# A change to a kernel

A Trainium2 kernel in raw Bass. Each change is traced through the code before it is run; then its result is given, and at the end why.

## The inputs

From the reference program:

~~~python
D_MODEL = 1024
BATCH = 1
SEQ = 256
DEPTH = 1
CHUNK = 64
N_MEM = 256
EPS = 1e-6
SB_HEADS = 8
SB_HEAD_DIM = 64
SB_WIDTH = SB_HEADS * SB_HEAD_DIM
SB_Q_BLOCK = 128
GDN_HEADS = 4
GDN_HEAD_DIM = 128
GDN_WIDTH = GDN_HEADS * GDN_HEAD_DIM
CONV_WIDTH = 4
X_HEADS = 4
X_HEAD_DIM = D_MODEL // X_HEADS
PEER_HEADS = 8
PEER_KEYS = 128
PEER_EXPERTS = PEER_KEYS * PEER_KEYS
PEER_TOPK = 16
PEER_QDIM = 256
PEER_TOKEN_BLOCK = 128
IN_SPLIT_SIZES = (SB_WIDTH, SB_WIDTH, SB_WIDTH, GDN_WIDTH, GDN_WIDTH, GDN_WIDTH, GDN_WIDTH,
                  GDN_HEADS, GDN_HEADS, D_MODEL, D_MODEL)
IN_COLS = 3 * SB_WIDTH + 4 * GDN_WIDTH + 2 * GDN_HEADS + 2 * D_MODEL
GLA_HEADS = 4
GLA_DK = 128
GLA_DV = 128
GLA_LOWRANK = 16
GLA_TAU = 16.0
GLA_QK = GLA_HEADS * GLA_DK
GLA_V = GLA_HEADS * GLA_DV
SGU_GROUPS = 4
SGU_GROUP_DIM = 128
SGU_BLOCK = 128
SGU_W = SGU_GROUPS * SGU_GROUP_DIM
PEER_DKEY = 256
PEER_NKEYS = 128
PEER_EXPERTS_2 = PEER_NKEYS * PEER_NKEYS
def setup_inputs(seed=0):
    out = dict(first_inputs(seed))
    for name, value in second_inputs(seed + 1).items():
        if name != "x":
            out[name + "_2"] = value
    return out
def setup_inputs(seed=0):
    import zlib
    import numpy as np
    out = dict(_drawn_inputs(seed))
    spreads = {}
    factors = {'g_cross': 3.327,
     'g_mem': 2.79,
     'gla_norm_g_2': 67.424,
     'sgu_ln_g_2': 154.462,
     'sgu_ln_b_2': 156.218,
     'sgu_b_2': 74.261,
     'g_peer': 3.065,
     'norm2_g_2': 21.175}
    for name, (base, spread) in spreads.items():
        noise = np.random.default_rng([zlib.crc32(name.encode()), seed]).standard_normal(out[name].shape)
        drawn = base * np.exp(spread * noise) if base else spread * noise
        out[name] = __import__('jax').numpy.asarray(drawn.astype(out[name].dtype))
    for name, factor in factors.items():
        out[name] = (out[name] * factor).astype(out[name].dtype)
    return out
~~~

## The kernel

This version passes the check below. Parts that the changes do not touch are left out, as marked.

~~~python
import itertools
from contextlib import ExitStack
import concourse.bass as bass
from concourse import mybir
ALU = mybir.AluOpType
ACT = mybir.ActivationFunctionType
AX = mybir.AxisListType
F32 = mybir.dt.float32
F32R = mybir.dt.float32r
I32 = mybir.dt.int32
U32 = mybir.dt.uint32
P = 128
S = 256
NT = S // P
D = 1024
KD = D // P
BANK = 512
BANKS = 8
# ... lines 19 to 24 left out
GH, GD = 4, 128
GW = GH * GD
TAPS = 4
XH, XD = 4, 256
NM = 256
PH, TOPK, NK = 8, 16, 128
LOWRANK = 16
GLA_TAU = 16.0
RAW, SPLIT, PARTS = 4, 2, 2
UNIT_COLS = 2 * P
UNIT = KD * UNIT_COLS
CHUNKS = 8
GAIN_SLOTS = 2
TK_STEPS, TK_PARTS, TK_SHIFTED = 27, 8, 18
RING, VRING = 8, 20
QSTEPS = PH + 2
EARLY, TK_EARLY = 8, 17
U_AHEAD = 6
# ... lines 43 to 48 stand in the diff
class Signal:
    def __init__(self, sem):
        self.sem, self.base, self.n = sem, 0, 0
    def up(self, by=1):
        self.n += by
        return by
    def at(self, k):
        return self.base + k
class Core:
    def __init__(self, nc, ctx):
        self.nc, self.ctx, self.signals, self.names = nc, ctx, {}, {}
        self.units, self.loaded, self.load_limit, self.query_slot, self.repeated = [], 0, 0, 0, set()
        self.used_at, self.high_parts, self.low_parts, self.reloads = {}, 0, 0, 0
        self.gains, self.gains_loaded, self.gains_used = [], 0, 0
        self.ps = ctx.enter_context(nc.psum_tensor("ps", [P, BANKS, BANK], F32))
# ... lines 64 to 66 left out
        return self.signals[name]
    def sb(self, name, shape, dt=F32, ctx=None, side=None):
# ... lines 69 to 76 stand in the diff
    def end_stage(self):
        for s in self.signals.values():
            s.base = s.n
    def load_gains(self, sp, ahead=GAIN_SLOTS):
        while self.gains_loaded < min(len(self.gains), self.gains_used + ahead):
            k = self.gains_loaded
            sig = self.named(f"gain_in{k % GAIN_SLOTS}")
            sp.dma_start(self.gain[:, k % GAIN_SLOTS, :],
                         self.gains[k].partition_broadcast(P)).then_inc(sig.sem, sig.up(16))
            self.gains_loaded += 1
    def sqrt_table(self):
        sig = self.named("sqrt_table")
        self.nc.scalar.activation(self.unread[:, :], self.ones[:, 0:1], ACT.Sqrt).then_inc(sig.sem, sig.up())
    def add_units(self, w, c0, cols, width=UNIT_COLS):
        kt = w.shape[0] // P
# ... lines 92 to 104 left out
        kt, cols = self.units[m][1:]
# ... lines 106 to 109 left out
        while self.loaded in self.repeated:
# ... lines 111 to 114 left out
        view, kt, _cols = self.units[m]
        sig = self.named(f"weights_in{m % RAW}")
# ... lines 117 to 130 left out
        sig = self.query_in(p)
# ... lines 132 to 141 left out
    def high(self, act, upto):
        while self.high_parts < upto:
            m, b = divmod(self.high_parts, PARTS)
            if b == 0:
                act.wait_ge(self.named(f"weights_in{m % RAW}").sem, 16 * self.loads_of(m))
                if m >= SPLIT:
                    act.wait_ge(self.named("projected").sem, self.used_at[m - SPLIT])
            self.nc.scalar.activation(self.part(self.w_hi, m, b), self.raw_part(m, b),
                                      ACT.Copy).then_inc(self.named("weights_high").sem, 1)
            self.high_parts += 1
    def low(self, v, upto):
        while self.low_parts < upto:
            m, b = divmod(self.low_parts, PARTS)
            v.wait_ge(self.named("weights_high").sem, self.low_parts + 1)
            self.nc.vector.tensor_tensor(self.part(self.w_lo, m, b), self.raw_part(m, b), self.part(self.w_hi, m, b).bitcast(F32),
                                         ALU.subtract).then_inc(self.named("weights_low").sem, 1)
            self.low_parts += 1
    def split_weights(self, m):
        kt, cols = self.units[m][1:]
        return tuple(t[:, m % SPLIT, 0:kt * cols].rearrange("p (k n) -> p k n", k=kt) for t in (self.w_hi, self.w_lo))
class Filler:
    def __init__(self, K, src, units, dsts):
        self.K, self.src, self.units, self.dsts = K, src, units, dsts
        self.out = K.named("filled")
        self.out_base, self.chunk, self.evacuations = self.out.n, 0, 0
        done = K.named("projected")
# ... lines 168 to 170 left out
        K = self.K
        ps, mm = K.ps, K.nc.tensor.matmul
        done = K.named("projected")
        for _n in range(min(chunks, CHUNKS * len(self.units) - self.chunk)):
# ... lines 175 to 196 left out
        self.K, self.src, self.units, self.dst = K, src, units, dst
        self.out, self.done = K.named("evacuated_vec"), K.named("projected")
        self.base, self.chunk, self.added = self.done.n, 0, 0
# ... lines 200 to 202 left out
        K = self.K
        for _n in range(min(chunks, KD * len(self.units) - self.chunk)):
# ... lines 205 to 217 left out
    def add(self, v):
        u = self.added
        c = self.units[u][1]
        v.wait_ge(self.done.sem, self.base + u + 1)
        self.K.nc.vector.tensor_tensor(self.dst[:, 1, c:c + UNIT_COLS], self.K.ps[:, 6 + u % 2, 0:UNIT_COLS], self.dst[:, 1, c:c + UNIT_COLS],
                                       ALU.add).then_inc(self.out.sem, self.out.up())
        self.added += 1
class Setup:
    def __init__(self, K, A):
        self.K, self.A = K, A
# ... lines 228 to 234 left out
    def keep(self, ap, pattern, base, channel, op=ALU.is_ge, fillv=0.0):
        self.K.nc.gpsimd.wait_ge(self.chk.sem, self.chk.n)
        self.K.nc.gpsimd.affine_select(out=ap, in_=ap, compare_op=op, fill=fillv, base=base, pattern=pattern,
                                       channel_multiplier=channel).then_inc(self.chk.sem, self.chk.up())
    def first(self):
        K, A, nc = self.K, self.A, self.K.nc
# ... lines 241 to 256 left out
    def loads(self, sp):
        K, A = self.K, self.A
# ... lines 259 to 270 left out
        for _n in range(1, RAW):
            K.load_unit(sp)
    def transposes(self, pe):
        K, nc, ps = self.K, self.K.nc, self.K.ps
# ... lines 275 to 280 left out
        K, nc, ps = self.K, self.K.nc, self.K.ps
# ... lines 282 to 286 left out
        K, sig = self.K, self.K.named("gate_exp")
# ... lines 288 to 290 left out
        K, chk, fill, keep, g = self.K, self.chk, self.fill, self.keep, self.K.nc.gpsimd
# ... lines 292 to 328 left out
def cols_jobs(K, units, src, dst, op, engine, arg=None, scale=1.0):
    out, c = [], 0
    for n in units:
        cols = K.units[n][2]
        for off in range(0, cols, UNIT_COLS):
            k = min(2, (cols - off) // P)
            d, a = dst, arg
            if len(dst.shape) == 3:
                d = dst[:, c:c + k, :]
                a = arg[:, c:c + k, :] if arg is not None else None
            out.append(("T", n, src, off, P, k, d, op, engine, a, scale))
            c += k
    return out
NORM_JOBS = [("N", None, None, 0, 0, 0, None, None, "V", None, 1.0)] * 2 * NT
def rows_jobs(K, units, src, dst, op, engine, scale=1.0, tiles=NT):
    out, c = [], 0
    for n in units:
        cols = K.units[n][2]
        out.append(("R", n, src, 0, cols, tiles, dst[:, 0:tiles, c:c + cols], op, engine, None, scale))
# ... lines 348 to 354 stand in the diff
        "projected", "evacuated_act", "evacuated_vec", "evacuation_step", "weights_low",
        "operand_high", "operand_low", "conv_padded", "conv_taps", "conv_silu", "gate_sigmoid"))
    sq_act, sq_vec, std, inv, normed, t_act = (K.named(n) for n in (
        "mean_square_act", "mean_square_vec", "std", "inv_std", "normed", "transposed_act"))
    small = ExitStack()
    if norm:
        n_src, n_rows, n_pair, n_at, n_waits, norm_arrived = norm
# ... lines 362 to 365 left out
    units_of = [j for j, job in enumerate(jobs) if job[0] != "N"]
    def evacuated(eng, upto):
# ... lines 368 to 385 stand in the diff
        @block.sync
        def _(sp):
            if setup:
# ... lines 389 to 393 left out
            if queries:
                wq, rows, ahead = queries
# ... lines 396 to 400 left out
                sp.wait_ge(wlo.sem, PARTS * last_unit)
# ... lines 402 to 405 left out
        def _(pool):
            if conv:
                nc.gpsimd.memset(conv[0][:, :, 0:TAPS - 1], 0.0).then_inc(padded.sem, padded.up())
            if setup:
                setup.constants(pool)
# ... lines 411 to 416 stand in the diff
                    pe.wait_ge(setup.params_out.sem, setup.params_out.at(2))
                if kind == "N":
                    T, half = divmod(n_jobs.index(j), 2)
# ... lines 420 to 426 stand in the diff
                if setup and j == n_waits:
                    setup.transposes(pe)
                if norm and j == n_waits:
                    evacuated(pe, n_jobs[-1] + 1)
                kt = K.units[n][1]
                hi, lo = K.split_weights(n)
                x_hi, x_lo = src
# ... lines 434 to 439 stand in the diff
                        pe.wait_ge(s_lo.sem, s_lo.at(split_waits[j, i]))
# ... lines 441 to 450 stand in the diff
        def _(act):
            def operand(upto):
                for s in range(s_hi.n - s_hi.base, len(splits)):
                    src, x_hi, x_lo, needs = splits[s]
                    if needs > upto:
                        break
                    if needs:
# ... lines 458 to 464 stand in the diff
                if norm and n_at and j == n_at[0]:
                    if norm_arrived:
                        act.wait_ge(norm_arrived.sem, 16)
                    for T in range(1 if both else NT):
                        nc.scalar.activation(K.XN[:, T, :], n_src[:, T, :], ACT.Square, scale=float(D) ** -0.5,
                                             accum_out=ss[:, T:T + 1]).then_inc(sq_act.sem, sq_act.up())
                    act.wait_ge(sq_act.sem, sq_act.n)
# ... lines 472 to 489 stand in the diff
                    i = conv[2].index(j - 2)
# ... lines 491 to 498 left out
        def _(v):
# ... lines 500 to 507 left out
            def convolve(c0):
                raw, cv = conv[0], conv[1]
                v.wait_ge(setup.params_out.sem, setup.params_out.at(1))
                v.wait_ge(padded.sem, padded.at(1))
                evacuated(v, 2 * NT + c0 // 2 + 1)
                for j in range(TAPS):
                    for c in range(c0, c0 + 2):
# ... lines 515 to 518 left out
                        else:
                            v.wait_ge(taps.sem, taps.n - 1)
                            nc.vector.scalar_tensor_tensor(out=cv[:, c, :], in0=raw[:, c, j:j + S], scalar=tap,
# ... lines 522 to 528 stand in the diff
                        if norm_arrived:
                            v.wait_ge(norm_arrived.sem, 16)
# ... lines 531 to 536 left out
                    v.wait_ge(K.named(f"gain_in{n_slot}").sem, 16 * n_load)
                    v.wait_ge(inv.sem, inv.at(1))
# ... lines 539 to 556 stand in the diff
                        nc.vector.tensor_tensor(dst, bank(j), dst, ALU.add).then_inc(e_vec.sem, e_vec.up())
                    elif op == "mul":
                        nc.vector.tensor_tensor(dst, bank(j), dst, ALU.mult).then_inc(e_vec.sem, e_vec.up())
                    else:
# ... lines 561 to 564 left out
                        v.wait_ge(e_vec.sem, e_vec.n)
                        nc.vector.tensor_tensor(dst, dst, arg, ALU.add).then_inc(e_vec.sem, e_vec.up())
# ... lines 567 to 573 left out
def stage_stick_breaking(K, qT, kT, v_rows, o_pair, fill):
    nc = K.nc
    ps = K.ps
    G = 4
    NG = SB_HEADS // G
    A, R = G * S, G * (S + P)
# ... lines 580 to 709 left out
    ps = K.ps
# ... lines 711 to 713 left out
        def sb(name, shape, dt=F32):
            return K.sb("gd_" + name, shape, dt, ctx)
# ... lines 716 to 722 left out
        last = fill.units[-1]
# ... lines 724 to 728 left out
        X_, XT, ZT = (sb(n, [P, NT, GH, CH]) for n in ("X", "XT", "ZT"))
# ... lines 730 to 1141 left out
    ps = K.ps
# ... lines 1143 to 1213 left out
            def low(h):
                v.wait_ge(o_out.sem, o_out.at(h + 1))
                ve.tensor_tensor(o_pair[1][:, 2 * h:2 * h + 2, :], ps[:, 4 + h % 2, :].rearrange("p (c s) -> p c s", s=S),
                                 o_pair[0][:, 2 * h:2 * h + 2, :].bitcast(F32), ALU.subtract).then_inc(o_low.sem, o_low.up())
# ... lines 1218 to 1260 left out
def stage_gla_sgu(K, qT, kr, vr, rT, alT, suT, sv, ya_pair, yb_pair, fill):
    nc = K.nc
    ps = K.ps
# ... lines 1264 to 1269 left out
    with ExitStack() as ctx, nc.Block() as block:
        def sb(name, shape, dt=F32):
            return K.sb("gl_" + name, shape, dt, ctx)
# ... lines 1273 to 1275 left out
        St = sb("S", [P, NCH, GH, P])
# ... lines 1277 to 1393 left out
        def _(act):
# ... lines 1395 to 1419 left out
            ac.activation(yaT[:, :, :], o, ACT.Copy).then_inc(o_out.sem, o_out.up())
# ... lines 1421 to 1424 left out
            ac.activation(sq[:, :, :], ps[:, 3:5, :].rearrange("p b (h s) -> p (b h) s", s=S), ACT.Ln,
                          scale=1.0 / GD, bias=K.eps[:, 0:1]).then_inc(on_sd.sem, on_sd.up())
            act.wait_ge(on_sd.sem, on_sd.at(1))
            ac.activation(sq[:, :, :], sq[:, :, :], ACT.Exp, scale=-0.5).then_inc(on_sd.sem, on_sd.up())
            for n, (y, pair) in enumerate(((ybT, yb_pair), (yaT, ya_pair))):
                act.wait_ge(y_made.sem, y_made.at(1 + n))
                ac.activation(pair[0][:, :, :], y[:, :, :], ACT.Copy).then_inc(y_high.sem, y_high.up())
            fill.evacuate(act, ACT.Sigmoid)
# ... lines 1433 to 1439 stand in the diff
    HEADS = NT * PH
    ROWS = HEADS * TOPK
    PER_T = PH * TOPK
    FIRST_LAST = ROWS - TOPK
    nb = -(-nkeys // 4)
    sq_act, std, inv, normed, t_ps, t_act, t_vec = (sg(n) for n in (
# ... lines 1446 to 1448 left out
    q_ps, wlo = sg("heads_out_psum"), sg("weights_low")
    u_used, pe_used, vec_used = sg("u_used"), sg("v_used_pe"), sg("v_used_vec")
    u_in = [sg(f"u_in{g}") for g in range(RING)]
    v_in = [sg(f"v_in{g}") for g in range(VRING)]
# ... lines 1453 to 1455 left out
    with ExitStack() as ctx, nc.Block() as block:
        def sb(name, shape, dt=F32):
            return K.sb("ex_" + name, shape, dt, ctx)
        more_rows = sb("v", [P, VRING - RING, D])
        scores = sb("scores", [P, NT, 2 * PH * NK])
        idx = sb("idx", [P, NT, PH * TOPK], I32)
# ... lines 1462 to 1472 left out
        ub = K.wring.rearrange("p a b -> p (a b)").rearrange("p (r d) -> p r d", d=D)
        first_row = 2 * K.query_slot
# ... lines 1475 to 1486 left out
        def square(act, T, k):
# ... lines 1488 to 1491 left out
            else:
                act.wait_ge(normed.sem, normed.at(NT + q))
# ... lines 1494 to 1497 left out
        def scaled(v, T, k):
# ... lines 1499 to 1505 left out
            nc.vector.scalar_tensor_tensor(out=rows_out[:, T, :], in0=rows_in[:, T, :], scalar=tiv[:, q:q + 1],
# ... lines 1507 to 1513 stand in the diff
        free = [(n + RING) % (VRING - RING) for n in range(VRING - RING)]
# ... lines 1515 to 1522 stand in the diff
            return slots[:j].count(slots[j])
        def u_arrived(v, i):
            sig, n = (v_in[i], 1) if i < RING else (u_in[i % RING], i // RING)
            v.wait_ge(sig.sem, sig.at(16 * n))
# ... lines 1527 to 1534 left out
        def on_vector(j):
# ... lines 1536 to 1543 stand in the diff
            for p in queries[1]:
                if p in (2, 3):
                    sp.wait_ge(wlo.sem, PARTS * (second.units[p][0] + 1))
# ... lines 1547 to 1549 left out
            sp.wait_ge(normed.sem, normed.at(NT))
            K.gains_used += 1
            K.load_gains(sp)
            if out is not None:
                for T in range(NT):
                    sp.wait_ge(normed.sem, normed.at(NT + T + 1))
                    sp.dma_start(out[T * P:(T + 1) * P, :], K.XN[:, T, :]).then_inc(stored.sem, stored.up(16))
# ... lines 1557 to 1564 stand in the diff
            ve = nc.vector
            def top_k(g, part):
                T, h = divmod(g, PH)
                hs = scores[:, T, h * 2 * NK:(h + 1) * 2 * NK].rearrange("p (a n) -> p a n", a=2)
                def after(n):
# ... lines 1570 to 1685 left out
            def weigh(g):
                v.wait_ge(g_exp.sem, g_exp.at(g + 1))
                ve.reciprocal(ginv[:, g % 2:g % 2 + 1], gsum[:, g % 2:g % 2 + 1]).then_inc(g_inv.sem, 1)
                if g >= 2:
                    v.wait_ge(dia.sem, dia.at(TOPK * (g - 1)))
# ... lines 1691 to 1693 left out
                                        in1=gate[:, g % 2, :], op0=ALU.mult, op1=ALU.mult).then_inc(wts.sem, 1)
            def add_tokens(T):
# ... lines 1696 to 1701 stand in the diff
            second.add(v)
            columns(0)
            K.low(v, PARTS * (second.units[3][0] + 1))
# ... lines 1705 to 1715 left out
            for g in range(HEADS):
                for s in range(TOPK):
# ... lines 1718 to 1723 left out
                    ve.scalar_tensor_tensor(out=uj[i % 2], in0=u_row(i), scalar=1.0, in1=tokens(g // PH),
                                            op0=ALU.mult, op1=ALU.mult, accum_out=hidden[:, g % 2, s:s + 1]).then_inc(u_used.sem, 1)
# ... lines 1726 to 1737 left out
            weigh(HEADS - 1)
# ... lines 1739 to 1744 stand in the diff
                ve.scalar_tensor_tensor(out=K.X[:, NT - 1, :], in0=value_slot(v_slot(j)), scalar=weight[:, (HEADS - 1) % 2, s:s + 1],
                                        in1=K.X[:, NT - 1, :], op0=ALU.mult, op1=ALU.add).then_inc(vec_used.sem, 1)
            v.wait_ge(vec_used.sem, vec_used.at(len(LAST_VEC)))
# ... lines 1748 to 1753 stand in the diff
                _p, t0, t1 = step(k)
# ... lines 1755 to 1757 left out
                nc.scalar.activation(qT[:, k % 2, :, t0 * P:t1 * P],
                                     ps[:, query_bank(k), :].rearrange("p (c t) -> p c t", c=2)[:, :, t0 * P:t1 * P],
                                     ACT.Copy).then_inc(q_out.sem, 1)
            def scored(k):
                p, t0, t1 = step(k)
                act.wait_ge(s_ps.sem, s_ps.at(k + 1))
                nc.scalar.activation(scores[:, t0:t1, 2 * p * NK:2 * (p + 1) * NK],
                                     ps[:, 2 + k % 2, :].rearrange("p (t c) -> p t c", t=NT)[:, t0:t1, :],
                                     ACT.Copy).then_inc(s_out.sem, 1)
# ... lines 1767 to 1811 left out
            for g in range(HEADS):
# ... lines 1813 to 1815 left out
                for s in range(TOPK):
# ... lines 1817 to 1826 left out
                    if n >= DIAGS:
                        act.wait_ge(pe_used.sem, pe_used.at(n - DIAGS + 1))
                    nc.scalar.activation(diag[:, n % DIAGS, :], K.ident[:, :], ACT.Copy,
                                         scale=weight[:, g % 2, s:s + 1]).then_inc(dia.sem, 1)
                for k in range(after):
                    if g == PH + 2 + 2 * k:
# ... lines 1833 to 1841 stand in the diff
                g, s = divmod(i, TOPK)
                if i == EARLY or s == 0:
                    pool.wait_ge(picked.sem, picked.at(g + 2 if i else 1))
                sig = u_in[i % RING]
                if i < RING:
                    sig = v_in[i]
                elif i < 2 * RING:
                    home_free(pool, (i - RING) // 2)
                else:
                    pool.wait_ge(u_used.sem, u_used.at(i - RING + 1))
                nc.gpsimd.indirect_dma_start(u_row(i), None, table_u, bass.IndirectOffsetOnAxis(
# ... lines 1853 to 1866 stand in the diff
            j = 0
            for i in range(U_AHEAD, ROWS):
                if i not in LEAD_GROWS and i < ROWS - TOPK or i % 2:
# ... lines 1870 to 1875 left out
        def _(pe):
# ... lines 1877 to 1904 left out
            def keys(b):
                if b == 0:
                    pe.wait_ge(sk_dma.sem, sk_dma.at(0))
                elif b == 1:
                    pe.wait_ge(second.out.sem, second.out.at(len(second.units)))
# ... lines 1910 to 1914 left out
            def columns(T):
                pe.wait_ge(normed.sem, normed.at(T + 1))
                if T:
                    pe.wait_ge(sk_out.sem, sk_out.at(nb))
                for half in range(2):
                    for k in range(4):
# ... lines 1921 to 1926 stand in the diff
            second.matmuls(pe, 2)
            query(0)
            second.matmuls(pe, 2)
# ... lines 1930 to 1941 left out
            for j in range(ROWS):
                if on_vector(j):
                    continue
# ... lines 1945 to 1950 stand in the diff
                    pe.wait_ge(s_out.sem, s_out.at(QSTEPS))
                ends = j == PER_T - 1 or n == ROWS - len(LAST_VEC) - 1
                for c in range(2):
                    last = mm(ps[:, 2 * T + c, :], diag[:, n % DIAGS, :], value_slot(v_slot(j))[:, c * BANK:(c + 1) * BANK],
                              start=j % PER_T == 0, stop=ends)
# ... lines 1956 to 1961 stand in the diff
                        (q_ps, QSTEPS), (q_out, QSTEPS), (s_ps, QSTEPS), (s_out, QSTEPS)):
# ... lines 1963 to 1970 stand in the diff
    K.end_stage()
def program(nc, A, out):
    with ExitStack() as root:
        K = Core(nc, root)
        sb = K.sb
        K.X = sb("X", [P, NT, D])
        K.XN = sb("XN", [P, NT, D])
        K.wring = sb("wring", [P, RAW, UNIT])
        K.gain = sb("gain", [P, GAIN_SLOTS, D])
        K.ident, K.ones, K.neg_ones, K.neg_tri, K.upper, K.lower, K.same = (
            sb(name, [P, P]) for name in ("ident", "ones", "neg_ones", "neg_tri", "upper", "lower", "same"))
        K.in_chunk = sb("in_chunk", [P, 2, P])
        K.id64, K.up64, K.low64 = (sb(name, [P, CH]) for name in ("id64", "up64", "low64"))
        K.level64 = sb("level64", [P, len(LEVELS), CH])
        K.eps, K.unread = sb("eps", [P, 1]), sb("unread", [P, 1])
        K.iota16i, K.iota16 = sb("iota16i", [P, TOPK], I32), sb("iota16", [P, TOPK])
        K.NPROW = TAPS * 3 * GH + 1 + GH
        K.prow, K.pcol = sb("prow", [64, P]), sb("pcol", [P, 64])
        K.gdn_gain = K.pcol[:, TAPS * 3 * GH:TAPS * 3 * GH + 1]
        K.gla_gain = K.pcol[:, TAPS * 3 * GH + 1:K.NPROW]
        K.wgu = sb("wgu", [LOWRANK, GW])
        K.a_log, K.a_exp, K.dt_bias = sb("a_log", [P, GH]), sb("a_exp", [P, GH]), sb("dt_bias", [P, GH])
        K.sgu_wT = sb("sgu_wT", [P, GH, P])
        K.gains = [A[n] for n in ("g_mix", "g_mem", "g_cross", "g_peer", "g_final", "norm1_g", "norm2_g", "final_g")]
        W1, W2 = A["w_in"], A["w_in_2"]
        gates1 = 3 * SB_W + 4 * GW + 2 * GH
        gates2 = 4 * GW + LOWRANK + 2 * GW
        add = K.add_units
        u_conv, u_sb, u_gz, u_ba = add(W1, 3 * SB_W, 3 * GW), add(W1, 0, 3 * SB_W), add(W1, 3 * SB_W + 3 * GW, GW), add(W1, 3 * SB_W + 4 * GW, 2 * GH)
        u_gate1 = add(W1, gates1, 2 * D)
        u_up1 = add(A["w_sb_up"], 0, D, BANK), add(A["w_gdn_up"], 0, D, BANK)
# ... lines 2002 to 2014 stand in the diff
        def split_pair(name, chunks, ctx):
# ... lines 2016 to 2018 left out
        def merge(ups, out_units, pa, pb, gA, gB, queries=None, norm=None, extra=None):
            with ExitStack() as c:
                pm = K.XNT if queries else split_pair("merged", KD, c)
                jobs = cols_jobs(K, ups[0], pa, gA, "mul", "V")
                jobs += cols_jobs(K, ups[1], pb, gA, "mul_add", "V", arg=gB)
                n, pairs = len(jobs), KD // 2
                out = rows_jobs(K, out_units[0:RAW], pm, K.X, "add", "V", tiles=1 if queries else NT)
# ... lines 2026 to 2063 left out
            sk1 = sb("sk1", [P, 2 * PH, P], ctx=first_keys, side="right")
# ... lines 2065 to 2072 left out
        with ExitStack() as c:
            c.enter_context(keys)
            c.enter_context(rows2)
            with ExitStack() as c2:
# ... lines 2077 to 2087 left out
                value_rows = sb("value_rows", [P, RING, D], ctx=rows1, side="right")
                stage_project(K, rows_jobs(K, u_co[0:RAW], pair, K.X, "add", "V", tiles=1), norm_next=True,
# ... lines 2090 to 2099 stand in the diff
                def second_rows(sp):
# ... lines 2101 to 2104 left out
                gA, gB = gates[:, 0:KD, :], gates[:, KD:2 * KD, :]
                ya, yb = split_pair("ya", GH, c2), split_pair("yb", GH, c2)
                with ExitStack() as c3:
# ... lines 2108 to 2122 stand in the diff
                merge(u_up2, u_out2, ya, yb, gA, gB, (A["peer_wq"], value_rows, (4, 5, 6, 7)))
            second = second_tile(u_out2)
            layer.close()
# ... lines 2126 to 2145 left out
    arrays, A = {}, {}
# ... lines 2147 to 2149 left out
        A[name if name in _KEEP or not name.endswith("_2") else name[:-2]] = ap
# ... lines 2151 to 2154 left out
~~~

## The check

Each version is built for the chip and then run in the instruction-level simulator with its race detector on. The run must end, and the outputs must be finite and agree with the reference within bounds. A version can fail by a data race, a semaphore race, a deadlock, NaN or inf, wrong values, a read of memory that it has not written, or a refusal by the build. The simulator fills memory that was never written with NaN and refuses most reads of bytes that still belong to an earlier tile. The race detector takes semaphore waits and drains, with what follows from them, as order. Queue order serves between TensorE's matmuls and transposes, except in the row-tile case below; on another engine it does not order a compute instruction's write after an earlier compute instruction's read, whatever the distance. It also counts as data races, when nothing orders them, two engines on one PSUM bank and 32-partition quadrant, reads included; two matmuls from different row tiles of one tiling mode into one bank and quadrant; and two Pool instructions in which different Q7 cores both read or both write the same 16 partitions, the cores being counted from each operand's start partition. A wait on an engine's compute instruction covers its earlier compute instructions. Most reads of SBUF or PSUM bytes last written under another tensor's name are refused, padding included.

## Change 1, to the kernel above

~~~diff
--- before.py
+++ after.py
@@ -43,6 +43,7 @@
 LEAD_GROWS = range(14, 22)
 QUERY_BEFORE = {8: 6, 20: 7, 36: 8, 52: 9}
 DIAGS = 12
+LAST_IN_RING = 2
 LAST_VEC = [2, 5, 7, 10, 13, 15]
 SHIFTS = 3
 LEVELS = [1, 2, 4, 8, 16, 32]
@@ -69,8 +70,11 @@
         n = self.names[name] = self.names.get(name, 0) + 1
         name = name if n == 1 else f"{name}_{n}"
         return (ctx or self.ctx).enter_context(self.nc.sbuf_tensor(name, shape, dt, side=side))
-    def open_layer(self):
+    def open_layer(self, reuse=False):
         layer = ExitStack()
+        if reuse:
+            self.sb("layer_home", [P, (NT * KD * S + 2 * SPLIT * UNIT)], F32, layer)
+            return layer
         self.XNT = tuple(self.sb(n, [P, KD, S], F32R, layer) for n in ("XNT_high", "XNT_low"))
         self.w_hi, self.w_lo = (self.sb(n, [P, SPLIT, UNIT], F32R, layer) for n in ("w_hi", "w_lo"))
         return layer
@@ -348,7 +352,7 @@
         c += cols
     return out
 def stage_project(K, jobs, splits=(), split_waits={}, conv=None, norm_next=False, sigmoid=None, queries=None,
-                  norm=None, extra=None, setup=None):
+                  norm=None, extra=None, setup=None, ahead=0):
     nc = K.nc
     ps = K.ps
     done, e_act, e_vec, step, wlo, s_hi, s_lo, padded, taps, silu, gate = (K.named(n) for n in (
@@ -368,18 +372,20 @@
         a = sum(1 for j in jobs[:upto] if j[8] == "A")
         if a:
             eng.wait_ge(e_act.sem, e_act.at(a))
-        if upto - a:
-            eng.wait_ge(e_vec.sem, e_vec.at(upto - a))
+        if upto - a > ahead:
+            eng.wait_ge(e_vec.sem, e_vec.at(upto - a - ahead))
+    def bank_of(j):
+        return (j + (BANKS // 2 if ahead else 0)) % BANKS
     def bank(j):
         kind, n, src, off, m, k, dst = jobs[j][:7]
         if kind == "T":
             m = dst.shape[0]
-            return ps[0:m, j % BANKS, 0:k * S].rearrange("p (c t) -> p c t", c=k) if k > 1 else ps[0:m, j % BANKS, 0:S]
-        return ps[:, j % BANKS, 0:k * m].rearrange("p (t c) -> p t c", t=k)
+            return ps[0:m, bank_of(j), 0:k * S].rearrange("p (c t) -> p c t", c=k) if k > 1 else ps[0:m, bank_of(j), 0:S]
+        return ps[:, bank_of(j), 0:k * m].rearrange("p (t c) -> p t c", t=k)
     first = [j for i, j in enumerate(units_of) if i == 0 or jobs[j][1] != jobs[units_of[i - 1]][1]]
     last_unit = jobs[-1][1]
     for j in units_of:
-        K.used_at[jobs[j][1]] = done.n + j + 1
+        K.used_at[jobs[j][1]] = done.n + j + 1 - ahead
     merged_at = min((j for j, _i in split_waits), default=0)
     prefetch = last_unit + 1 if queries else min(last_unit + 2, K.load_limit)
     with nc.Block() as block:
@@ -411,6 +417,8 @@
         @block.tensor
         def _(pe):
             for j, (kind, n, src, off, m, k, dst, op, e, arg, scale) in enumerate(jobs):
+                if j < ahead:
+                    continue
                 if j >= BANKS:
                     evacuated(pe, j - BANKS + 1)
                 if setup and j == 6:
@@ -420,7 +428,7 @@
                     if n_at:
                         pe.wait_ge(normed.sem, normed.at(T + 1))
                     for i in range(4):
-                        last = nc.tensor.transpose(ps[:, j % BANKS, i * P:(i + 1) * P],
+                        last = nc.tensor.transpose(ps[:, bank_of(j), i * P:(i + 1) * P],
                                                    n_rows[:, T, (half * 4 + i) * P:(half * 4 + i + 1) * P], K.ident[:, :])
                     last.then_inc(done.sem, done.up())
                     continue
@@ -434,6 +442,8 @@
                 by_chunk = any((j, i) in split_waits for i in range(kt))
                 order = itertools.product(range(kt), range(k)) if by_chunk else ((i, c) for c in range(k) for i in range(kt))
                 for i, c in order:
+                    if ahead and j == units_of[0] and i < kt // PARTS:
+                        continue
                     if j in first and c == 0 and i % (kt // PARTS) == 0:
                         pe.wait_ge(wlo.sem, PARTS * n + i // (kt // PARTS) + 1)
                     if c == 0 and (j, i) in split_waits:
@@ -441,10 +451,10 @@
                     for p, (w, x) in enumerate(((hi, x_hi), (hi, x_lo), (lo, x_hi))):
                         start, stop = i == 0 and p == 0 and (c == 0 or not by_chunk), i == kt - 1 and p == 2
                         if kind == "T":
-                            last = nc.tensor.matmul(ps[:, j % BANKS, c * S:(c + 1) * S], w[:, i, off + c * P:off + c * P + P],
+                            last = nc.tensor.matmul(ps[:, bank_of(j), c * S:(c + 1) * S], w[:, i, off + c * P:off + c * P + P],
                                                     x[:, i, :], start=start, stop=stop, skip_group_check=by_chunk)
                         else:
-                            last = nc.tensor.matmul(ps[:, j % BANKS, c * m:(c + 1) * m], x[:, i, c * P:(c + 1) * P], w[:, i, :],
+                            last = nc.tensor.matmul(ps[:, bank_of(j), c * m:(c + 1) * m], x[:, i, c * P:(c + 1) * P], w[:, i, :],
                                                     start=start, stop=stop, skip_group_check=by_chunk)
                 last.then_inc(done.sem, done.up())
         @block.scalar
@@ -458,7 +468,7 @@
                         evacuated(act, needs)
                     nc.scalar.activation(x_hi[:, :, :], src[:, :, :], ACT.Copy).then_inc(s_hi.sem, s_hi.up())
             if not setup:
-                K.high(act, PARTS * jobs[units_of[0]][1] + (PARTS if units_of[0] == 0 else 1))
+                K.high(act, PARTS * jobs[units_of[0]][1] + (PARTS if units_of[0] == 0 or ahead else 1))
             if sigmoid is not None:
                 nc.scalar.activation(sigmoid, sigmoid, ACT.Sigmoid).then_inc(gate.sem, gate.up())
             for j, (kind, n, src, off, m, k, dst, op, e, arg, scale) in enumerate(jobs):
@@ -472,18 +482,20 @@
                     if both:
                         act.wait_ge(sq_vec.sem, sq_vec.at(NT - 1))
                     nc.scalar.activation(sd[:, :], ss[:, :], ACT.Sqrt, bias=K.eps[:, 0:1]).then_inc(std.sem, std.up())
+                if j < ahead:
+                    continue
                 if kind == "N":
                     T, half = divmod(n_jobs.index(j), 2)
-                    act.wait_ge(done.sem, done.at(j + 1))
+                    act.wait_ge(done.sem, done.at(j + 1 - ahead))
                     nc.scalar.activation(n_pair[0][:, half * 4:half * 4 + 4, T * P:(T + 1) * P],
-                                         ps[:, j % BANKS, :].rearrange("p (k t) -> p k t", k=4), ACT.Copy).then_inc(t_act.sem, t_act.up())
+                                         ps[:, bank_of(j), :].rearrange("p (k t) -> p k t", k=4), ACT.Copy).then_inc(t_act.sem, t_act.up())
                     continue
                 if j in first:
                     K.high(act, min(PARTS * (n + 2), PARTS * prefetch))
                 if setup and j == n_waits:
                     setup.copies(act)
                 if e == "A":
-                    act.wait_ge(done.sem, done.at(j + 1))
+                    act.wait_ge(done.sem, done.at(j + 1 - ahead))
                     nc.scalar.activation(dst, bank(j), op, scale=scale).then_inc(e_act.sem, e_act.up())
                 operand(j + 1)
                 if conv and j - 2 in conv[2]:
@@ -522,7 +534,7 @@
                                                            in1=cv[:, c, :], op0=ALU.mult,
                                                            op1=ALU.add).then_inc(taps.sem, taps.up())
             if not setup:
-                K.low(v, PARTS * jobs[units_of[0]][1] + (PARTS if units_of[0] == 0 else 1))
+                K.low(v, PARTS * jobs[units_of[0]][1] + (PARTS if units_of[0] == 0 or ahead else 1))
             for j, (kind, n, src, off, m, k, dst, op, e, arg, scale) in enumerate(jobs):
                 if norm and n_at and j == n_at[1]:
                     if both:
@@ -539,18 +551,20 @@
                     for T in range(NT):
                         nc.vector.scalar_tensor_tensor(out=n_rows[:, T, :], in0=n_src[:, T, :], scalar=iv[:, T:T + 1], in1=K.gain[:, n_slot, :],
                                                        op0=ALU.mult, op1=ALU.mult).then_inc(normed.sem, normed.up())
+                if j < ahead:
+                    continue
                 if kind == "N":
                     i = n_jobs.index(j)
                     T, half = divmod(i, 2)
                     hi, lo = (x[:, half * 4:half * 4 + 4, T * P:(T + 1) * P] for x in n_pair)
-                    v.wait_ge(t_act.sem, t_act.at(i + 1))
-                    nc.vector.tensor_tensor(lo, ps[:, j % BANKS, :].rearrange("p (k t) -> p k t", k=4), hi.bitcast(F32),
+                    v.wait_ge(t_act.sem, t_act.at(i + 1 - ahead))
+                    nc.vector.tensor_tensor(lo, ps[:, bank_of(j), :].rearrange("p (k t) -> p k t", k=4), hi.bitcast(F32),
                                             ALU.subtract).then_inc(e_vec.sem, e_vec.up())
                     continue
                 if j in first:
                     K.low(v, min(PARTS * (n + 2), PARTS * prefetch))
                 if e == "V":
-                    v.wait_ge(done.sem, done.at(j + 1))
+                    v.wait_ge(done.sem, done.at(j + 1 - ahead))
                     if op == "scale":
                         nc.vector.tensor_scalar(dst, bank(j), scale, None, ALU.mult).then_inc(e_vec.sem, e_vec.up())
                     elif op == "add":
@@ -1433,7 +1447,7 @@
             K.high(act, PARTS * (f[-1] + 2))
             fill.evacuate(act, ACT.Sigmoid)
     K.end_stage()
-def stage_peer(K, rows, sk, nkeys, sk_dma, table_u, table_v, gelu, after, second, queries, out=None):
+def stage_peer(K, rows, sk, nkeys, sk_dma, table_u, table_v, gelu, after, second, queries, out=None, unit=None):
     nc = K.nc
     ps = K.ps
     sg = K.named
@@ -1507,7 +1521,12 @@
                                            in1=K.gain[:, n % GAIN_SLOTS, :], op0=ALU.mult, op1=ALU.mult).then_inc(normed.sem, normed.up())
         def tokens(T):
             return ps[:, 2 * NT + 2 * T:2 * NT + 2 * T + 2, :].rearrange("p b c -> p (b c)")
+        last_home = ((unit + RAW - 1) % RAW if unit else 0) * 2
+        def last_ring(n):
+            return (last_home + n - VRING - first_row) % RING
         def value_slot(n):
+            if n >= VRING:
+                return ub[:, last_home + n - VRING, :]
             return more_rows[:, n, :] if n < VRING - RING else rows[:, n - VRING + RING, :]
         def u_row(i):
             return value_slot(i) if i < RING else ub[:, (first_row + i) % RING, :]
@@ -1515,8 +1534,9 @@
         slots = list(free)
         for p in range(RAW):
             slots += free + [VRING - RING + 2 * p, VRING - RING + 2 * p + 1]
-        while len(slots) < ROWS:
+        while len(slots) < ROWS - LAST_IN_RING:
             slots.append(min(range(VRING), key=lambda n: max(j for j, m in enumerate(slots) if m == n)))
+        slots += range(VRING, VRING + LAST_IN_RING)
         def v_slot(j):
             return slots[j]
         def v_use(j):
@@ -1536,8 +1556,14 @@
             return j >= FIRST_LAST and j - FIRST_LAST in LAST_VEC
         def on_tensor(j):
             return j if j < FIRST_LAST else FIRST_LAST + sum(1 for i in range(FIRST_LAST, j) if not on_vector(i))
+        in_more = [j for j in range(ROWS) if slots[j] < VRING - RING]
+        more_tensor, more_vector = ([j for j in in_more if on_vector(j) == which][-1] for which in (False, True))
         def v_arrived(eng, j):
             n = v_slot(j)
+            if n >= VRING:
+                sig = u_in[last_ring(n)]
+                eng.wait_ge(sig.sem, sig.at(16 * (ROWS // RING)))
+                return
             eng.wait_ge(v_in[n].sem, v_in[n].at(16 * (v_use(j) + (2 if n < RING else 1))))
         @block.sync
         def _(sp):
@@ -1557,8 +1583,12 @@
                 sp.wait_ge(stored.sem, stored.n)
             else:
                 sp.wait_ge(u_used.sem, u_used.at(ROWS))
+                v_arrived(sp, ROWS - 3)
                 K.load_limit = len(K.units)
-                for _n in range(RAW):
+                for n in range(RAW):
+                    if n == RAW - 1:
+                        sp.wait_ge(pe_used.sem, pe_used.at(ROWS - len(LAST_VEC)))
+                        sp.wait_ge(vec_used.sem, vec_used.at(len(LAST_VEC)))
                     K.load_unit(sp)
         @block.vector
         def _(v):
@@ -1696,6 +1726,11 @@
                 v.wait_ge(pe_used.sem, pe_used.at(on_tensor(PER_T * (T + 1))))
                 ve.tensor_tensor(K.X[:, T, :], K.X[:, T, :], ps[:, 2 * T:2 * T + 2, :].rearrange("p b c -> p (b c)"),
                                  ALU.add).then_inc(out_r.sem, 1)
+            def first_low(half):
+                v.wait_ge(t_act.sem, t_act.at(NT + half + 1))
+                hi, lo = (x[:, half * 4:half * 4 + 4, 0:P] for x in K.XNT)
+                ve.tensor_tensor(lo, ps[:, 2 * NT + half, :].rearrange("p (k t) -> p k t", k=4), hi.bitcast(F32),
+                                 ALU.subtract).then_inc(second.out.sem, second.out.up())
             normalise(0)
             K.low(v, PARTS * (second.units[2][0] + 1))
             second.add(v)
@@ -1739,6 +1774,8 @@
             v.wait_ge(wts.sem, wts.at(HEADS))
             for n, s in enumerate(LAST_VEC):
                 j = FIRST_LAST + s
+                if unit and n >= len(LAST_VEC) - 3 and n < len(LAST_VEC) - 1:
+                    first_low(n - len(LAST_VEC) + 3)
                 v_arrived(v, j)
                 if n:
                     v.wait_ge(vec_used.sem, vec_used.at(n))
@@ -1748,6 +1785,8 @@
             add_tokens(NT - 1)
             for k in range(after):
                 scaled(v, NT - 1, k)
+                if unit and k == 0:
+                    K.low(v, PARTS * unit + 1)
         @block.scalar
         def _(act):
             def query(k):
@@ -1833,9 +1872,18 @@
                         square(act, 0, k)
                 if g + 1 < HEADS:
                     gate_exp(g + 1)
+            if unit:
+                act.wait_ge(pe_used.sem, pe_used.at(on_tensor(more_tensor) + 1))
+                act.wait_ge(vec_used.sem, vec_used.at(LAST_VEC.index(more_vector - FIRST_LAST) + 1))
+                for half in range(2):
+                    act.wait_ge(second.done.sem, second.base + len(second.units) + half + 1)
+                    nc.scalar.activation(K.XNT[0][:, half * 4:half * 4 + 4, 0:P],
+                                         ps[:, 2 * NT + half, :].rearrange("p (k t) -> p k t", k=4), ACT.Copy).then_inc(t_act.sem, t_act.up())
             K.sqrt_table()
             for k in range(after):
                 square(act, NT - 1, k)
+                if unit:
+                    K.high(act, PARTS * unit + k + 1)
         @block.gpsimd
         def _(pool):
             def gather_u(i):
@@ -1853,14 +1901,17 @@
                     ap=idx[:, g // PH, i % PER_T:i % PER_T + 1], axis=0)).then_inc(sig.sem, 16)
             def gather_v(j):
                 n = v_slot(j)
-                if v_use(j):
+                sig = v_in[n] if n < VRING else u_in[last_ring(n)]
+                if n >= VRING:
+                    pool.wait_ge(u_used.sem, u_used.at(ROWS))
+                elif v_use(j):
                     pool.wait_ge(pe_used.sem, pe_used.at(max(m for m in range(j) if slots[m] == n) + 1))
                 elif n >= VRING - RING:
                     home_free(pool, RAW + (n - VRING + RING) // 2)
                 elif n < RING:
                     pool.wait_ge(u_used.sem, u_used.at(n + 1))
                 nc.gpsimd.indirect_dma_start(value_slot(n), None, table_v, bass.IndirectOffsetOnAxis(
-                    ap=idx[:, j // PER_T, j % PER_T:j % PER_T + 1], axis=0)).then_inc(v_in[n].sem, 16)
+                    ap=idx[:, j // PER_T, j % PER_T:j % PER_T + 1], axis=0)).then_inc(sig.sem, 16)
             pool.wait_ge(second.done.sem, second.base + len(second.units))
             for i in range(U_AHEAD):
                 gather_u(i)
@@ -1921,6 +1972,20 @@
                         last = nc.tensor.transpose(ps[:, 2 * NT + 2 * T + half, k * P:(k + 1) * P],
                                                    K.XN[:, T, (half * 4 + k) * P:(half * 4 + k + 1) * P], K.ident[:, :])
                     last.then_inc(t_ps.sem, t_ps.up())
+            def first_columns():
+                pe.wait_ge(normed.sem, normed.at(NT + after))
+                for half in range(2):
+                    for k in range(4):
+                        last = nc.tensor.transpose(ps[:, 2 * NT + half, k * P:(k + 1) * P],
+                                                   K.X[:, 0, (half * 4 + k) * P:(half * 4 + k + 1) * P], K.ident[:, :])
+                    last.then_inc(second.done.sem, second.done.up())
+            def first_product():
+                hi, lo = K.split_weights(unit)
+                pe.wait_ge(second.out.sem, second.out.at(len(second.units) + 2))
+                pe.wait_ge(wlo.sem, PARTS * unit + 1)
+                for i in range(KD // PARTS):
+                    for p, (w, x) in enumerate(((hi, K.XNT[0]), (hi, K.XNT[1]), (lo, K.XNT[0]))):
+                        mm(ps[:, 0, 0:UNIT_COLS], x[:, i, 0:P], w[:, i, :], start=i == 0 and p == 0, stop=False)
             second.matmuls(pe, 2 * KD)
             keys(0)
             columns(0)
@@ -1945,6 +2010,8 @@
                 T, n = j // PER_T, on_tensor(j)
                 if j in QUERY_BEFORE:
                     query(QUERY_BEFORE[j])
+                if unit and j == FIRST_LAST - TOPK:
+                    first_columns()
                 pe.wait_ge(dia.sem, dia.at(n + 1))
                 v_arrived(pe, j)
                 if j == PER_T:
@@ -1956,6 +2023,8 @@
                 last.then_inc(pe_used.sem, 1)
                 if j in QUERY_BEFORE:
                     score(QUERY_BEFORE[j])
+            if unit:
+                first_product()
         for sig, by in ((tk, TK_EARLY + TK_STEPS * HEADS), (picked, HEADS + 1), (u_used, ROWS), (pe_used, ROWS - len(LAST_VEC)),
                         (vec_used, len(LAST_VEC)), (dia, ROWS - len(LAST_VEC)), (out_r, NT), (x_ps, NT), (g_exp, HEADS), (g_inv, HEADS),
                         (act_r, HEADS), (wts, HEADS), (ready, HEADS),
@@ -1963,8 +2032,8 @@
             sig.up(by)
         for sig in u_in:
             sig.up(16 * (ROWS // RING - 1))
-        for j in range(ROWS):
-            v_in[v_slot(j)].up(16)
+        for n in slots:
+            (v_in[n] if n < VRING else u_in[last_ring(n)]).up(16)
         for sig in v_in[:RING]:
             sig.up(16)
     K.gains_used = first_gain + 1 + after
@@ -2002,13 +2071,13 @@
         u_mix = add(A["w_mix_out"], 0, D)
         u_ckv, u_cq, u_co = add(A["w_ckv"], 0, 2 * D), add(A["w_cq"], 0, D), add(A["w_co"], 0, D)
         u_co += K.repeat_units(u_co[0:2])
-        u_q2, u_k2, u_v2, u_r2 = (add(W2, n * GW, GW) for n in range(4))
+        u_k2, u_q2, u_v2, u_r2 = (add(W2, n * GW, GW) for n in (1, 0, 2, 3))
         u_al, u_su, u_sv = add(W2, 4 * GW, P, P), add(W2, 4 * GW + LOWRANK, GW), add(W2, 5 * GW + LOWRANK, GW)
         u_gate2 = add(W2, gates2, GW) + add(W2, gates2 + D, D) + add(W2, gates2 + GW, GW)
         u_up2 = add(A["w_branch_a"], 0, D, BANK), add(A["w_branch_b"], 0, D, BANK)
         u_out2 = add(A["w_out"], 0, D)
         u_out2 += K.repeat_units(u_out2[0:2])
-        K.load_limit = u_q2[0]
+        K.load_limit = u_k2[0]
         layer = K.open_layer()
         setup = Setup(K, A)
         setup.first()
@@ -2090,10 +2159,10 @@
                               queries=(A["w_pq"], value_rows, (4, 5, 6)))
             second = second_tile(u_co)
             layer.close()
-            stage_peer(K, value_rows, sk1, 2 * PH, sk_dma, A["peer_u"], A["peer_v"], ACT.Gelu, 2, second, (A["w_pq"], (1, 7, 2, 3)))
+            stage_peer(K, value_rows, sk1, 2 * PH, sk_dma, A["peer_u"], A["peer_v"], ACT.Gelu, 2, second, (A["w_pq"], (1, 7, 2, 3)), unit=u_k2[0])
             rows1.close()
             first_keys.close()
-            layer = K.open_layer()
+            layer = K.open_layer(reuse=True)
             K.X, K.XN = K.XN, K.X
             with ExitStack() as c2:
                 K.bgate, K.ln_g, K.ln_b, K.sgu_bias = (sb(n, [P, GW], ctx=c2) for n in ("bgate", "ln_g", "ln_b", "sgu_bias"))
@@ -2108,15 +2177,18 @@
                     q2, r2, su = (sb("g2_" + n, [P, GH, S], ctx=c3) for n in ("q", "r", "su"))
                     k2, v2, sv = (sb("g2_" + n, [P, NT, GW], ctx=c3) for n in ("k", "v", "sv"))
                     al = sb("g2_al", [LOWRANK, S], ctx=c3)
-                    jobs = cols_jobs(K, u_q2, K.XNT, q2, "scale", "V", scale=float(GD) ** -0.5)
-                    jobs += rows_jobs(K, u_k2, K.XNT, k2, "scale", "V")
+                    second_half = tuple(x[:, :, P:2 * P] for x in K.XNT)
+                    jobs = rows_jobs(K, u_k2[0:1], K.XNT, k2, "scale", "V", tiles=1)
+                    jobs += rows_jobs(K, u_k2[0:1], second_half, k2[:, 1:2, :], "scale", "V", tiles=1)
+                    jobs += rows_jobs(K, u_k2[1:2], K.XNT, k2[:, :, UNIT_COLS:2 * UNIT_COLS], "scale", "V")
+                    jobs += cols_jobs(K, u_q2, K.XNT, q2, "scale", "V", scale=float(GD) ** -0.5)
                     jobs += rows_jobs(K, u_v2, K.XNT, v2, "scale", "V")
                     jobs += cols_jobs(K, u_r2, K.XNT, r2, ACT.Silu, "A")
                     jobs += cols_jobs(K, u_al, K.XNT, al[:, :], "scale", "V")
                     jobs += cols_jobs(K, u_su, K.XNT, su, ACT.Gelu_apprx_tanh, "A")
                     jobs += rows_jobs(K, u_sv, K.XNT, sv, ACT.Gelu_apprx_tanh, "A")
                     jobs += cols_jobs(K, u_gate2[0:2], K.XNT, gA[:, 0:4, :], ACT.Sigmoid, "A")
-                    stage_project(K, NORM_JOBS + jobs, norm=(K.X, K.XN, K.XNT, None, 2 * NT, None), extra=second_rows)
+                    stage_project(K, NORM_JOBS + jobs, norm=(K.X, K.XN, K.XNT, None, 2 * NT + 1, None), extra=second_rows, ahead=2)
                     fill = Filler(K, K.XNT, u_gate2[2:8], [gates[:, c:c + 2, :] for c in (8, 10, 12, 14, 4, 6)])
                     stage_gla_sgu(K, q2, k2, v2, r2, al, su, sv, ya, yb, fill)
                 value_rows = sb("value_rows", [P, RING, D], ctx=rows2, side="right")
~~~

### Trace

1. The hunks, in order.
- `LAST_IN_RING = 2` is new.
- `open_layer(reuse=True)` allocates only `layer_home`; `K.XNT`, `K.w_hi` and `K.w_lo` stay the old handles.
- `stage_project` gains `ahead`. It shifts banks by 4, shifts `projected`, `transposed_act` and `evacuated_vec` counts by 2, and skips jobs 0 and 1 and half of the first product.
- `stage_peer` gains `unit`. Values 254 and 255 go into `wring` rows on `u_in` semaphores. The SP loads get new waits.
- New in `stage_peer`: `first_columns` (banks 4, 5), the ACT copies, `first_low`, `first_product` (bank 0), and early `K.high` and `K.low`.
- In `program`, k2 precedes q2, the job list is rebuilt, and `ahead=2` with `n_waits` 5 is passed.

2. Home bytes. `layer_home` holds 2·8·256 + 2·2·2048 = 12288 floats, or 48 KiB. The old layer is 8+8+16+16 = 48 KiB. `more_rows` is 12·4 KiB = 48 KiB, so rows 0-3 lie over XNT and rows 4-11 over the w pair if it starts there. Does the old handle still own its bytes in the next stage? The layer was closed before `stage_peer`, whose allocations are gone again at `open_layer(reuse=True)`. The rows and keys that are shown carry side="right". The reservation therefore returns to the same left position. Nothing writes under `layer_home`, so reads of XNT and w find bytes last written under their own names.

3. Slots. `free` is 8,9,10,11,0..7. The list has 12 + 4·14 = 68 entries. From j=68 the least-recent rule cycles 12,13,14,15,16,17,8,9,10,11,0..7,18,19 with period 20. For j=240 the position is 172 mod 20 = 12, which gives slot 2. Then 241..245 take 3,4,5,6,7, 246 and 247 take 18 and 19, 248..253 take 12..17, and 254 and 255 take 20 and 21. The length is 256. Slots below 12 end at j=244 (tensor) and j=245 (vector, s=5). So `more_tensor` is 244 and `more_vector` is 245.

4. Could ACT and Vector wait on each other? ACT waits `vec_used.at(LAST_VEC.index(5) + 1)`, which is 2. Vector calls `first_low` at n=3 and n=4, after n=0, 1 and 2 are issued. The `pe_used` wait is on_tensor(244)+1 = 244, and PE needs only diagonals, which ACT issued before this block. No cycle forms here.

5. Are all readers of `more_rows` finished before XNT_high is rewritten? `pe_used` 244 covers tensor reads through j=244, and `vec_used` 2 covers j=242 and 245. XNT_low is written by Vector after `t_act`, which follows those waits. w_hi is written by ACT later in the same queue, behind them. w_lo is written after `add_tokens(NT - 1)`, with all of `pe_used` and `vec_used` waited on.

6. `first_columns` at j=224 waits `normed.at(4)`: two normalise increments and two `scaled` for T=0. `tokens(0)`, banks 4 and 5, is read by Vector products of g<8, which precede these. Can PE be starved at that point? `square(act, 0, 1)` comes at g=12, where ACT's diagonals need `pe_used` below 208. Pool lags its value gathers by about 10, so it waits on rows near j-20, below 224. Where Vector calls `scaled(v, 0, 1)` is left out. Even after the products of g=14, `weigh(14)`'s own wait on `dia` would be for 208.

7. It transposes `K.X[:, 0, ...]`. With `after` 2, the last scaling appears to land in X (the choosing lines are left out). The later swap makes it `K.XN`, the `n_rows` of the next stage. This agrees with the layout.

8. `t_act.at(NT + half + 1)` presumes two earlier `t_act` increments in this stage. The ACT lines that make them are left out. `t_act.up()` keeps the host count consistent. With that, `first_low(0)` reads bank 4 while ACT reads bank 5, so the banks differ.

9. `first_product` writes bank 0 after `second.out.at(4 + 2)`, the second `first_low`. `add_tokens(0)` is earlier on Vector, so bank 0 has been read. `wlo` ≥ PARTS*unit+1 covers part 0 of w_lo, and through `weights_high` part 0 of w_hi. Chunks 0..3 are used, with start at i=0.

10. Does a cycle arise at the tail? ACT does square 0, high part 0, square 1, high part 1. Vector does scaled 0, low part 0, scaled 1. Low part 0 needs high part 0, which needs only the first SP load. That load needs `u_used` 256 and value 253. SP's fourth load waits on `pe_used` 250 and `vec_used` 6, neither of which needs `first_product`. It drains.

11. Values 254 and 255 go to `last_home` = ((unit+3)%4)*2, the slot of the fourth load, so the first three loads touch other rows. Pool waits `u_used.at(ROWS)`, after every `gather_u` is issued, since `gather_v` lags. Semaphore: index (row - first_row) mod 8 is that of `u_row`. It stood at 16·31, and the value adds 16, giving 16·32 = 16*(ROWS//RING). No two DMAs share it in flight. The host adds 16·31 and then 16. In the second call `unit` is None: rows 0 and 1, no loads, same arithmetic.

12. Next stage. `bank_of`: jobs 2, 3, 4, 5 take banks 6, 7, 0, 1. Job 4 is `units_of[0]`, bank 0, k=1. It skips i<4 and continues with start False on the open group, after waiting `wlo` PARTS*n+2. Output columns are 0:256 in both. `projected` for j=2 is 1 and for j=4 is 3, as j+1-2. The two increments in `first_columns` go through `second.done.up()`, so the base includes them.

13. Does job 4 read anything unwritten? It reads `x[:, i, 0:P]`, written and waited for in the peer stage. ACT writes P:2P meanwhile, which are other bytes. Job 5 reads the second half after `evacuated(pe, 4)`, which is `e_vec.at(2)`, jobs 2 and 3. Job 8 on bank 4 waits for nothing, as 1 > 2 is false. That bank was read by `first_low` in the earlier block. Job 10 waits `e_vec.at(1)`, job 2, bank 6.

14. Unit order k, q, v, r matches the job order. `used_at` takes the last job of the shared unit, j=5. `K.high` at stage start finds both parts done, and `K.low` adds part 1. k2's slices 0:256 and 256:512 are filled for both token tiles.

15. Operand rules: `first_low` has one PSUM input and one SBUF input, at partition 0. Transposes are fp32 to fp32. The Trainium skill's PSUM page says a start clears the whole bank's bits; bank 0 has only this group open then, and transposes go to other banks.

16. Weighing. No printed line yields a failure. The riskiest new access is the XNT_high write over `more_rows` before the stage's end, closed by the two ACT waits with counts 244 and 2. What remains open is the unseen `t_act` count and unseen scratch uses. The forecast is a pass.

Verdict before the run: it passes the check (chance of passing: 77 in 100).

### Result

The version passed the check. It also gave the right result on a Trainium2 chip.

## Why change 1 passed

A near version read memory that it had not written, or went out of bounds:

~~~text
RuntimeError: Attempt to read data for sbuf tensor w_hi_2 (id: 123) accessed memory that's potentially conflicting with
  - w_hi (line 72, 
~~~

From that version to this one:

~~~diff
--- before.py
+++ after.py
@@ -71,6 +71,9 @@
         name = name if n == 1 else f"{name}_{n}"
         return (ctx or self.ctx).enter_context(self.nc.sbuf_tensor(name, shape, dt, side=side))
-    def open_layer(self):
+    def open_layer(self, reuse=False):
         layer = ExitStack()
+        if reuse:
+            self.sb("layer_home", [P, (NT * KD * S + 2 * SPLIT * UNIT)], F32, layer)
+            return layer
         self.XNT = tuple(self.sb(n, [P, KD, S], F32R, layer) for n in ("XNT_high", "XNT_low"))
         self.w_hi, self.w_lo = (self.sb(n, [P, SPLIT, UNIT], F32R, layer) for n in ("w_hi", "w_lo"))
@@ -2160,5 +2163,5 @@
             rows1.close()
             first_keys.close()
-            layer = K.open_layer()
+            layer = K.open_layer(reuse=True)
             K.X, K.XN = K.XN, K.X
             with ExitStack() as c2:
~~~

The fragile point is that data crosses a stage boundary in the layer's memory. In the peer stage `K.high(act, PARTS * unit + k + 1)` and `K.low(v, PARTS * unit + 1)` write both high parts and the first low part of the first k2 unit through the old `K.w_hi` and `K.w_lo`. The columns of the first token tile go into the old `K.XNT`. The next stage reads them: `K.low` takes part 1 of `w_hi`, and the first product continues with chunks 4 to 7.

In the near version `open_layer()` made new tensors there. The first of them to be refused was `w_hi_2`, whose bytes had last been written as `w_hi`. The message names both tensors. The reading instruction is not printed; it is likely that `K.low` or the first product. The deciding rule is the check's: most reads of bytes last written under another tensor's name are refused.

With `reuse=True` only `layer_home` is allocated. It has 4096 + 8192 = 12288 floats, 48 KiB, the size of the four old tensors. It holds the space, nothing is written under its name, and the handles stay the old ones.

The old bytes also lie under the peer stage's `more_rows`, if that starts at the same place. ACT's waits for `pe_used` 244 and `vec_used` 2 put the last reads of those rows, j=244 and j=245, before the first overwrite.

The trace in hindsight. The forecast was right. Step 2 decided it: it counted 48 KiB and saw that the old handles keep their names. Step 5 closed the overwrite.

Step 4 is false in "PE needs only diagonals": each tensor row also runs `v_arrived(pe, j)`.

Step 10 is false in "needs only the first SP load": `K.high` also waits for `projected` to reach `used_at[m - SPLIT]`, the last use of unit-2. Neither wait closes a cycle, as the run ended.

Steps 6 (Pool's lag of "about 10", where `scaled(v, 0, 1)` stands), 7 (last scaling into X), 8 (two earlier `t_act` increments), 9 (place of `add_tokens(0)`) and 11 (all `gather_u` issued first) rested on left-out lines. The pass is consistent with them but does not show Pool's lag. The chip result was right too.

To carry over. When a change writes data in one stage for a later stage to read, check that the tensor it is read through is not allocated anew over those bytes in between, and that nothing is written there under another name. For most reads the reader must use the tensor that wrote them, even where a new tensor would have the same address and shape.
